# A change to a kernel

A Trainium2 kernel in raw Bass. Each change is traced through the code before it is run; then its result is given, and at the end why.

## The inputs

From the reference program:

~~~python
D_MODEL = 1024
BATCH = 1
SEQ = 512
DEPTH = 1
N_META = 16
D_MIX = 2 * D_MODEL
D_SSD = D_MIX // 2
SSD_HEAD_DIM = 64
SSD_HEADS = D_SSD // SSD_HEAD_DIM
SSD_GROUPS = 2
SSD_HEADS_PER_GROUP = SSD_HEADS // SSD_GROUPS
SSD_STATE = 128
SSD_CONV = 4
SSD_CHUNK = 256
D_XBC = D_SSD + 2 * SSD_GROUPS * SSD_STATE
D_S5 = D_MIX - D_SSD
S5_GROUP_WIDTH = 16
S5_GROUPS = D_S5 // S5_GROUP_WIDTH
S5_STATE = 64
D_FF = 4 * D_MODEL
D_IN_PROJ = D_SSD + D_XBC + SSD_HEADS + D_S5
NORM_EPS = 1e-5
DT_MIN = 0.001
DT_MAX = 0.1
_first_inputs = first_inputs
_narrow_inputs = first_inputs
DEPTH_2 = 2
CTX_LEN = 256
GRID_W = 64
CONV_DIM = 512
CONV_K = 31
NA_HEADS = 8
HEAD_DIM = 64
NA_DIM = NA_HEADS * HEAD_DIM
NA_KH_MAX = 8
NA_KW = 16
ROPE_THETA = 10000.0
FFN_DIM = 2816
FFN_CONV_K = 3
N_BRANCH = 2
EPS = 1e-6
GLU_END = 2 * CONV_DIM
QKV_END = GLU_END + 3 * NA_DIM
IN_DIM = QKV_END + N_BRANCH * D_MODEL
_drawn_inputs = setup_inputs
def setup_inputs(seed=0):
    out = dict(first_inputs(seed))
    for name, value in second_inputs(seed + 1).items():
        if name != "x":
            out[name + "_2"] = value
    return out
def setup_inputs(seed=0):
    import zlib
    import numpy as np
    out = dict(_drawn_inputs(seed))
    spreads = {}
    factors = {'lam_re': 6.675,
     'ctx_2': 2.748,
     'norm1_g_2': 8.0,
     'conv_dw_b_2': 8.0,
     'conv_ln_g_2': 8.0,
     'conv_ln_b_2': 8.0,
     'na_rpb_2': 8.0,
     'norm2_g_2': 6.392,
     'ffn_dw_b_2': 6.896,
     'final_norm_g_2': 2.837}
    for name, (base, spread) in spreads.items():
        noise = np.random.default_rng([zlib.crc32(name.encode()), seed]).standard_normal(out[name].shape)
        drawn = base * np.exp(spread * noise) if base else spread * noise
        out[name] = jnp.asarray(drawn.astype(out[name].dtype))
    for name, factor in factors.items():
        out[name] = (out[name] * factor).astype(out[name].dtype)
    return out
~~~

## The kernel

This version passes the check below. Parts that the changes do not touch are left out, as marked.

~~~python
import math
import numpy as np
import concourse.bass as bass
import concourse.mybir as mybir
from concourse.alu_op_type import AluOpType as ALU
F32 = mybir.dt.float32
F32R = mybir.dt.float32r
ACT = mybir.ActivationFunctionType
AX = mybir.AxisListType
P = 128
DM = 1024
NT = DM // P
SEQ, N_META = 512, 16
# ... lines 14 to 27 left out
CONV, KTAP = 512, 31
PADT = KTAP // 2
# ... lines 30 to 36 left out
R = 4
CREDIT = 4
U_U, U_DT, U_XBC, U_Z = 0, 8, 9, 21
U_OUT1, U_GLU, U_OUT2, U_FF = 29, 37, 53, 61
N_B1 = U_FF + 4 * 16
N_ADA = 2 * 48
U_ADA = U_GLU + R
N_LAYER = 20 + 24 + 8 + 16 + 8 + 16 + 8 + 12 + 8
N_UNITS = N_B1 + 3 * N_LAYER + 8
# ... lines 46 to 48 left out
def vec_layout():
    at = 0
    for name, n in ([("g_mix", 8), ("cw0", 12), ("cw1", 12), ("cw2", 12), ("cw3", 12), ("cb", 12),
                     ("dtb", 1), ("alog", 1), ("dskip", 8), ("g_ssd", 8), ("b_glu", 16), ("g_s5", 8),
                     ("g_mlp", 8), ("g_final", 8), ("gf2", 8), ("c", 16), ("eps5", 1), ("eps6", 1), ("halfpi", 1), ("one", 1)]
                    + [(f"{n}{l}", k) for l in range(2) for n, k in
                       (("bada", 48), ("n1", 8), ("n2", 8), ("dw", 4 * KTAP), ("dwb", 4), ("lng", 4), ("lnb", 4),
# ... lines 56 to 62 left out
class Steps:
    def __init__(self, sem, names, first=0):
        self.sem, self.names, self.n = sem, names, len(names)
        self.first, self.taken = first, 0
    def part(self, passes):
        s = Steps(self.sem, self.names, self.taken)
        self.taken += passes
# ... lines 70 to 72 left out
    def past(self, step, i=0, back=0):
        return (i + (self.first + CREDIT - back)) * self.n + self.names.index(step) + 1
def build(nc, A, out):
    base, K = 16640, 1024
    def at(name, shape, offset, dt=F32):
        assert base + offset + int(np.prod(shape[1:])) * 4 <= 229368, name
        return nc.alloc_sbuf_tensor_at(name, shape, dt, offset=base + offset, align_bytes=4)
# ... lines 80 to 87 left out
    whi = at("whi", [P, R, 8, P], 16 * K, F32R)
    wlo = at("wlo", [P, R, 8, P], 32 * K, F32R)
    O_H, O_HC, O_X = 48 * K, 64 * K, 72 * K
    res = at("res", [P, NT, SEQ], O_H)
    resc = at("resc", [P, NT, CTX], O_HC)
    XB = NT * TM * 4
    xhi = at("xhi", [P, NT, TM], O_X, F32R)
    xlo = at("xlo", [P, NT, TM], O_X + XB, F32R)
    O_HH = O_X + 2 * XB
    O_HL = O_HH + 16 * K
    hhi = at("hhi", [P, NT, SEQ], O_HH, F32R)
    hlo = at("hlo", [P, NT, SEQ], O_HL, F32R)
    O_C = O_HL + 16 * K
# ... lines 101 to 107 left out
    O_KC = O_M + 832 + 256
    kctx = at("kctx", [P, 4, CTX], O_KC)
    vctx = at("vctx", [P, 2, CONV], O_KC + 4 * K)
    SC = O_KC + 8 * K
    ps = nc.alloc_psum_tensor("ps", [P, 8, 512], F32)
# ... lines 113 to 120 left out
    def col(name, k=0):
        return vec[:, bass.ds(VEC[name][0] + k, 1)]
    def colr(name, n, k=0):
        return vec[:, VEC[name][0] + k:VEC[name][0] + k + n]
# ... lines 125 to 128 left out
    acc_free = [sem(f"acc_free{s}") for s in range(R)]
# ... lines 130 to 136 left out
    def loop(eng, n, body):
        if n == 1:
            body(0)
        else:
            with eng.Fori(0, n) as i:
                body(i)
# ... lines 143 to 146 left out
    def split_hi(act, g, i=0, rb=0):
        if g >= N_UNITS:
# ... lines 149 to 153 left out
    def split_lo(pool, g, i=0, rb=0):
        if g >= N_UNITS:
# ... lines 156 to 159 left out
    def pool_units(pool, U, n, per=4):
        def body(i):
            for j in range(per):
                split_lo(pool, U + j + R, i, per // R)
        loop(pool, n, body)
    def act_units(act, U, n, per=4):
# ... lines 166 to 168 left out
        loop(act, min(n, (N_UNITS - R - U) // per), body)
    def pe_unit(pe, g, i, rb, xh, xl, T, nk=8, ready=None, dual=False, wide=False, c0=0):
        s, rnd = slot(g, i, rb)
        pe.wait_ge(lo_done[s], raw_round(g if g < U_GLU else g + R, i, rb) + (1 if g < U_GLU else 0))
        pe.wait_ge(acc_free[s], rnd + 1)
        parts = [(s, 0, T)] if not wide else [(2 * s, 0, T)] if T <= 512 else [(2 * s, 0, HALF), (2 * s + 1, HALF, TM)]
        last = None
        for kt in range(nk):
            if ready is not None:
# ... lines 178 to 188 left out
    def read_out(g, i=0, rb=0, back=0):
        return slot(g, i, rb)[1] + 2 - back
    def all_freed(eng, U):
        for s in range(R):
            eng.wait_ge(acc_free[s], (U - 1 - s) // R + 2 if U > s else 1)
    NS = SC + 32 * K
# ... lines 195 to 202 left out
    def norm_act(act, n, src, T, eps, ready=None, split=True, shift=None, dst=None):
        for kt in range(NT):
            if ready is not None:
# ... lines 206 to 211 left out
        act.activation(flat(o, T), ps[:, 6:8, 0:HALF] if T > 512 else ps[:, 7, 0:T], ACT.Sqrt,
                                  bias=col(eps)).then_inc(n_root.sem, 1)
        if split:
            for kt in range(NT):
                act.wait_ge(n_t.sem, n_t.past("t", hi_before[n] + kt))
                b = shift(kt) if shift else 0.0
                act.activation((dst or (xhi, xlo))[0][:, kt, 0:T], ntt[:, kt % 2, 0:T], ACT.Identity, bias=b).then_inc(n_hi.sem, 1)
# ... lines 219 to 226 left out
    def norm_dve(dve, n, src, T, gain, split=True, shift=None, dst=None):
# ... lines 228 to 237 left out
        dve.reciprocal(r, r)
# ... lines 239 to 268 left out
    xin = at("xin", [P, NT, TM], O_HH)
    cin = at("cin", [P, 2, 3 + TM + 1], O_HH)
    cac = at("cac", [P, 2, TM], O_HH + 8 * (TM + 4))
    zs = at("zs", [P, NT, SEQ], O_HL)
    uT = at("uT", [P, NT, TM], SC)
    xbc = at("xbc", [P, XBC_TILES, NCH * CHUNK], SC + 4 * NT * TM)
# ... lines 275 to 281 left out
    s_conv = steps("conv", "conv")
# ... lines 283 to 295 left out
    def proj_act(act):
        def u_body(i):
            for j in range(4):
                s, rnd = slot(U_U + j, i, 1)
                act.wait_ge(unit_done[s], rnd + 2)
                act.activation(flat(uT[:, i * 4 + j], TM), acc(s, TM), ACT.Copy).then_inc(acc_free[s], 1)
# ... lines 302 to 305 left out
        act.activation(flat(dtx[:, :], TM), ps[0:16, 2 * s:2 * s + 2, 0:HALF], ACT.Identity, bias=col("dtb")[0:16]).then_inc(acc_free[s], 1)
        act.activation(sp1[:, 0:1], col("alog")[0:16], ACT.Exp).then_inc(s_dta.sem, 1)
        split_hi(act, U_DT + R)
        act.wait_ge(s_dtd.sem, s_dtd.past("absneg"))
        act.activation(dty[:, :], dty[:, :], ACT.Exp)
        act.drain()
        act.activation(dty[:, :], dty[:, :], ACT.Ln, bias=1.0).then_inc(s_dta.sem, 1)
        act.wait_ge(s_cz, 1)
        def x_body(i):
            for j in range(4):
# ... lines 316 to 318 left out
                act.wait_ge(s_conv.sem, s_conv.past("conv", m, 2))
                act.activation(flat(cin[:, j % 2, 3:3 + TM], TM), acc(s, TM), ACT.Copy).then_inc(acc_free[s], 1)
                split_hi(act, U_XBC + j + R, i, 1)
                act.wait_ge(s_conv.sem, s_conv.past("conv", m))
                act.activation(xbc[:, m, FRONT:], cac[:, j % 2], ACT.Silu).then_inc(s_xbc.sem, 1)
        loop(act, 3, x_body)
        def z_body(i):
            for j in range(4):
                s, rnd = slot(U_Z + j, i, 1)
                act.wait_ge(unit_done[s], rnd + 2)
                act.activation(zs[:, i * 4 + j], acc(s, SEQ), ACT.Silu).then_inc(acc_free[s], 1)
                split_hi(act, U_Z + j + R, i, 1)
        loop(act, 2, z_body)
    def proj_dve(dve):
# ... lines 333 to 335 left out
        dve.wait_ge(acc_free[U_DT % R], U_DT // R + 2)
# ... lines 337 to 347 left out
        def body(i):
            for j in range(4):
                m = i * 4 + j
                dve.wait_ge(acc_free[(U_XBC + j) % R], read_out(U_XBC + j, i, 1))
                dve.wait_ge(s_xbc.sem, s_xbc.past("x", m, 2))
                o = cac[:, j % 2]
                dve.tensor_scalar(o, cin[:, j % 2, 0:TM], col("cw0", m), col("cb", m), ALU.mult, ALU.add)
                for k in range(1, 4):
                    dve.drain()
                    ins = dve.scalar_tensor_tensor(o, cin[:, j % 2, k:k + TM], col(f"cw{k}", m), o, ALU.mult, ALU.add)
# ... lines 358 to 369 left out
    def ada_dve(dve):
        for l in range(2):
            b = colr(f"bada{l}", 48).unsqueeze(2).to_broadcast([P, 48, 2])
            dve.tensor_tensor(mod[:, l], mod[:, l], b, ALU.add)
        dve.drain()
        for l in range(2):
            for k, off in ((0, 8), (1, 32)):
                g = colr(f"n{k + 1}{l}", 8).unsqueeze(2).to_broadcast([P, 8, 2])
# ... lines 378 to 390 left out
    ce = at("ce", [P, 16, CHUNK], O_H + 8 * K)
    eb = at("eb", [P, 16, CHUNK], O_HH)
# ... lines 393 to 397 left out
    def ssd_pe(pe):
        all_freed(pe, U_OUT1)
        def body(c):
# ... lines 401 to 412 left out
            for h in range(16):
                last = pe.matmul(bc[:, h], ident[0:16, h:h + 1].to_broadcast([16, P]), ads[:, 0], start=True, stop=True)
# ... lines 415 to 427 left out
    def ssd_act(act):
        def body(c):
            act.wait_ge(d_p.sem, d_p.past("bc", c))
            act.wait_ge(d_v.sem, d_v.past("state", c, 1))
            act.activation(eb[:, :], bc, ACT.Exp).then_inc(d_a.sem, 1)
            act.wait_ge(d_v.sem, d_v.past("dl", c))
            act.activation(wd[:, :], wd[:, :], ACT.Exp).then_inc(d_a.sem, 1)
            act.activation(dte[:, :], dte[:, :], ACT.Exp).then_inc(d_a.sem, 1)
        loop(act, NCH, body)
    def ssd_pool(pool):
        def body(c):
# ... lines 439 to 441 left out
            for g in range(2):
                h = slice(8 * g, 8 * g + 8)
                ins = pool.tensor_tensor(ce[:, h], eb[:, h], xc[:, 10 + g].unsqueeze(1).to_broadcast([P, 8, CHUNK]), ALU.mult)
            ins.then_inc(d_g.sem, 1)
        loop(pool, NCH, body)
    def ssd_dve(dve):
# ... lines 448 to 451 left out
        def body(c):
            t = bass.ds(c * CHUNK, CHUNK)
# ... lines 454 to 462 left out
            dve.tensor_tensor(cbm[:, :], ps[:, 3, 0:256].rearrange("p (a b) -> p a b", a=2),
                                      tri.unsqueeze(1).to_broadcast([P, 2, CHUNK]), ALU.mult).then_inc(d_v.sem, 1)
            dve.drain()
            dve.tensor_tensor(xdt[:, :], ps[:, 0:2].rearrange("p a (h d) -> p (a h) d", d=HEAD),
                                      adt[:, 1].unsqueeze(2).to_broadcast([P, 16, HEAD]), ALU.mult).then_inc(d_v.sem, 1)
# ... lines 468 to 473 left out
            dve.tensor_tensor(xe[:, :], xdt[:, :], dte[:, :].unsqueeze(2).to_broadcast([P, 16, HEAD]), ALU.mult).then_inc(d_v.sem, 1)
            for g in range(2):
                h = slice(8 * g, 8 * g + 8)
                ins = dve.tensor_tensor(wd[:, h], wd[:, h], cbm[:, g].unsqueeze(1).to_broadcast([P, 8, CHUNK]), ALU.mult)
            ins.then_inc(d_v.sem, 1)
            dve.wait_ge(d_p.sem, d_p.past("y", c))
            for m in range(8):
                ins = dve.scalar_tensor_tensor(Y[:, m, t], xc[:, m], col("dskip", m),
# ... lines 482 to 484 left out
            dve.tensor_tensor(st[:, :], st[:, :], eb[:, :, CHUNK - 1:].to_broadcast([P, 16, HEAD]), ALU.mult)
# ... lines 486 to 495 left out
    def add_pe(pe, U, n, xh, xl, T, nk=8, ready=None):
        if ready is not None:
# ... lines 498 to 500 left out
    def add_dve(dve, U, n, dst, T, gate=None):
        def body(i):
            for j in range(4):
# ... lines 504 to 507 left out
                if gate is None:
# ... lines 509 to 511 left out
                ins.then_inc(acc_free[s], 1)
        loop(dve, n, body)
        dve.drain()
    Z1, Z2, ZB = O_HC, SC + 4 * NT * TM, O_KC
# ... lines 516 to 560 left out
    def s5_param_act(act):
        act.wait_ge(s_5in, 48)
        act.wait_ge(s_yg.sem, s_yg.past("gated"))
        act.activation(q(LS), q(LS), ACT.Exp).then_inc(e_pa.sem, 1)
        act.wait_ge(e_pv.sem, e_pv.past("ls"))
        act.activation(q(MG), q(X1), ACT.Exp)
        act.activation(q(M8), q(X1), ACT.Exp, scale=8.0).then_inc(e_pa.sem, 1)
        act.wait_ge(e_pv.sem, e_pv.past("angle"))
        act.activation(q(SN), q(RR), ACT.Sin)
        act.activation(q(CN), q(Q1), ACT.Sin, bias=col("halfpi"), scale=-1.0).then_inc(e_pa.sem, 1)
    def s5_param_dve(dve):
# ... lines 572 to 602 left out
        dve.reciprocal(q(DEN), q(DEN))
# ... lines 604 to 614 left out
        wide = lambda x: x.unsqueeze(2).to_broadcast([P, NPAIR, 16])
        cmul(dve, bbar[:, 0], bbar[:, 1], (bc5[:, 0], bc5[:, 1]), (wide(q(CR)), wide(q(CI))), ta, tb)
        for a, n in ((1, 1), (2, 2), (4, 4)):
            ta, tb = (t[:, 0:n * NPAIR].rearrange("p (a b) -> p a b", a=n) for t in (t1, t2))
            b = tuple(pw[:, r, a].unsqueeze(1).to_broadcast([P, n, NPAIR]) for r in range(2))
# ... lines 620 to 627 left out
        while n < NB:
            m = min(n, NB - n)
            for c0 in range(0, m, 16):
                w = min(16, m - c0)
                ta, tb = (t[:, 0:NPAIR * w].rearrange("p (a b) -> p a b", a=NPAIR) for t in (t1, t2))
                b = tuple(q(E8 + r).unsqueeze(2).to_broadcast([P, NPAIR, w]) for r in range(2))
# ... lines 634 to 639 left out
    def s5_dve(dve):
        def body(i):
            pr = bass.ds(i * 4, 4)
# ... lines 643 to 646 left out
            pk = tuple(pw[:, r, 0:8, pr].rearrange("p k q -> p q k").unsqueeze(3).to_broadcast([P, 4, 8, 16]) for r in range(2))
            bb = tuple(bbar[:, r, pr].unsqueeze(2).to_broadcast([P, 4, 8, 16]) for r in range(2))
            cmul(dve, ba[:, 0], ba[:, 1], bb, pk, ta, tb)
            ta, tb = (t[:, 0:576].rearrange("p (q k h) -> p q k h", q=4, k=9) for t in (t1, t2))
            pk = tuple(pw[:, r, 0:9, pr].rearrange("p k q -> p q k").unsqueeze(3).to_broadcast([P, 4, 9, 16]) for r in range(2))
            cc = tuple(bc5[:, 2 + r, pr].unsqueeze(2).to_broadcast([P, 4, 9, 16]) for r in range(2))
# ... lines 653 to 671 left out
            dve.tensor_tensor(dd[:, :], ident[0:16, 0:16].unsqueeze(1).to_broadcast([16, 8, 16]),
                              d5[:, bass.ds(i * 8, 8)].unsqueeze(2).to_broadcast([16, 8, 16]), ALU.mult)
# ... lines 674 to 677 left out
            dve.tensor_copy(dec[:, :, 1:], pm[:, M8, pr].unsqueeze(2).to_broadcast([P, 4, NB - 1]))
# ... lines 679 to 711 left out
            dve.tensor_copy(mod[:, :].rearrange("p l m c -> p (l m c)")[:, bass.ds(i * 24, 24)], ps[:, 3, 0:24]).then_inc(s_ac, 1)
            dve.drain()
        loop(dve, NT, body)
    def s5_pe(pe):
        pe.wait_ge(s_m0, 1)
        all_freed(pe, U_GLU)
# ... lines 718 to 796 left out
    sgl = at("sgl", [P, 2, SEQ], SC + 16 * K)
    s5o = at("s5o", [P, NT, SEQ], SC)
    def pairs_pe(pe, U, n, xh, xl, T):
        loop(pe, n, lambda i: [pe_unit(pe, U + j, i, 1, xh, xl, T) for j in range(4)])
    def glu_act(act):
        act.wait_ge(f_v.sem, f_v.past("lo", NT - 1))
        def body(i):
            for j in range(2):
                split_hi(act, U_GLU + 2 * j + R, i, 1)
                s, rnd = slot(U_GLU + 2 * j + 1, i, 1)
                act.wait_ge(unit_done[s], rnd + 2)
                act.wait_ge(acc_free[(U_GLU + 2 * j) % R], read_out(U_GLU + 2 * j, i, 1, 1))
                act.activation(sgl[:, j], ps[:, s, :], ACT.Sigmoid, bias=col("b_glu", i * 2 + j + 8)).then_inc(acc_free[s], 1)
                split_hi(act, U_GLU + 2 * j + 1 + R, i, 1)
        loop(act, 4, body)
    def glu_dve(dve):
        def body(i):
            for j in range(2):
                s, rnd = slot(U_GLU + 2 * j, i, 1)
                dve.wait_ge(unit_done[s], rnd + 2)
                dve.wait_ge(acc_free[(U_GLU + 2 * j + 1) % R], read_out(U_GLU + 2 * j + 1, i, 1))
                ins = dve.scalar_tensor_tensor(s5o[:, i * 2 + j], ps[:, s, :], col("b_glu", i * 2 + j), sgl[:, j], ALU.add, ALU.mult)
                ins.then_inc(acc_free[s], 1)
            dve.drain()
        loop(dve, 4, body)
    rl = at("rl", [P, 2, SEQ], SC)
    m_v, m_h, m_l = steps("mlp_square", "v"), steps("mlp_hi", "hi"), steps("mlp_lo", "lo")
    rv = at("rv", [P, 2, SEQ], SC + 4 * K)
# ... lines 825 to 836 left out
    def mlp_act(act):
        act.wait_ge(n_hi.sem, n_hi.past("hi", hi_before[NORM["mlp"]] + NT - 1))
        def chunk(c):
            for m in range(8):
                s, rnd = slot(U_FF + m, c, 4)
                act.wait_ge(unit_done[s], rnd + 2)
                act.wait_ge(m_v.sem, m_v.past("v", c * 8 + m, 2))
                ins = act.activation(rl[:, m % 2], ps[:, s, :], ACT.Relu)
                ins.then_inc(acc_free[s], 1)
                split_hi(act, U_FF + m + R, c, 4)
                act.wait_ge(m_v.sem, m_v.past("v", c * 8 + m))
                act.activation(hhi[:, m], rv[:, m % 2], ACT.Copy).then_inc(m_h.sem, 1)
            for m in range(8):
                split_hi(act, U_FF + 8 + m + R, c, 4)
        loop(act, 4, chunk)
    def mlp_dve(dve):
        def chunk(c):
            for m in range(8):
                dve.wait_ge(acc_free[(U_FF + m) % R], read_out(U_FF + m, c, 4))
                dve.wait_ge(m_h.sem, m_h.past("hi", c * 8 + m, 2))
                dve.tensor_tensor(rv[:, m % 2], rl[:, m % 2], rl[:, m % 2], ALU.mult).then_inc(m_v.sem, 1)
                dve.wait_ge(m_h.sem, m_h.past("hi", c * 8 + m))
                dve.tensor_tensor(hlo[:, m], rv[:, m % 2], hhi[:, m].bitcast(F32), ALU.subtract).then_inc(m_l.sem, 1)
                if m % 2:
                    dve.drain()
            for m in range(8):
                s, rnd = slot(U_FF + 8 + m, c, 4)
                dve.wait_ge(unit_done[s], rnd + 2)
                ins = dve.tensor_tensor(res[:, m], res[:, m], ps[:, s, :], ALU.add)
                ins.then_inc(acc_free[s], 1)
            dve.drain()
        loop(dve, 4, chunk)
    qT = at("qT", [P, 4, SEQ], SC)
    kT = at("kT", [P, 4, 6 * P], SC + 8 * K)
# ... lines 871 to 878 stand in the diff
    kcs = at("kcs", [P, CTX], O_HL + 13 * K)
    raw = at("raw", [P, 2, SEQ], O_HL + 8 * K)
# ... lines 881 to 887 stand in the diff
    mlo = at("mlo", [P, NT, SEQ], SC + 16 * K, F32R)
    gt = at("gt", [P, 2 * NT, SEQ], SC)
    mv = at("mv", [P, 2, SEQ], SC + 40 * K)
# ... lines 891 to 898 stand in the diff
    class Pass:
        def __init__(self, key, layer, lat, U):
            self.key, self.l, self.lat, self.U = key, layer, lat, U
            self.bias0 = 64 * layer
            self.T = SEQ if lat else CTX
            self.res = res if lat else resc
            self.ci = 0 if lat else 1
            full, nu = self.U != U_KV, 4 * 2 * (4 if lat else 2)
            def s(name, *names, passes):
                if name not in shared:
                    shared[name] = steps(name, *names)
                return shared[name].part(passes if full or name[:3] in ("qk_", "v_r", "v_t", "v_d") else 0)
            nq = 8 if full else 4
            self.q_p = s("qk_rot", "rot", passes=nq if lat else 0)
            self.q_v = s("qk_done", "q", passes=nq)
            self.v_p, self.v_v = (
# ... lines 915 to 920 stand in the diff
                s(f"attn_{k}", k, passes=nu) for k in ("scores", "max", "exp", "turned", "copied", "values", "out"))
            self.o_p, self.o_a, self.o_v = (s(f"aout_{k}", k, passes=4) for k in ("t", "hi", "lo"))
            self.m_v, self.m_h = s("merge_v", "v", "lo", passes=8), s("merge_h", "hi", passes=8)
            self.f_a, self.f_v, self.f_h = (s("ffn_a", "a", "g", passes=22), s("ffn_v", "h", "lo", passes=22),
                                            s("ffn_s", "silu", "hi", passes=22))
        def src(self, kt):
            return self.res[:, kt, 0:self.T]
        def gain(self, k):
            return lambda kt: gm[:, self.l, k, kt, self.ci:self.ci + 1]
        def modv(self, part):
            return lambda kt: mod[:, self.l, bass.ds(part * 8 + kt, 1), self.ci]
        def norm(self, k):
            return NORM[f"{self.key}{'ab'[k]}"]
    def grid(ap):
        return ap.rearrange("p (r c) -> p c r", r=GH)
    def bycol(ap):
        return ap.rearrange("p (c r) -> p c r", r=GH)
    def inproj_pe(pe, p, glu=True):
        n0 = p.norm(0)
        for kt in range(NT):
            pe.wait_ge(n_lo.sem, n_lo.past("lo", hi_before[n0] + kt))
        if glu:
            loop(pe, 2, lambda i: [pe_unit(pe, p.U + j, i, 1, xhi, xlo, p.T) for j in range(4)])
        Uq, nq = (p.U + 8, 8) if glu else (p.U, 4)
        if glu:
            def qk(i):
                for j in range(4):
                    pe_unit(pe, Uq + j, i, 1, xhi, xlo, p.T)
                    if p.lat:
                        rotate(i, i * 4 + j, j)
            def rotate(i, m, j):
                pe.wait_ge(acc_free[(Uq + j) % R], read_out(Uq + j, i, 1))
                pe.wait_ge(p.q_v.sem, p.q_v.past("q", m, 2))
# ... lines 954 to 959 left out
        for j in range(4):
            pe_unit(pe, Uv + j, 0, 0, xhi, xlo, p.T)
            pe.wait_ge(acc_free[(Uv + j) % R], read_out(Uv + j))
# ... lines 963 to 967 left out
    def inproj_act(act, p, glu=True):
        T = p.T
        if glu:
            def gb(i):
                for j in range(2):
# ... lines 973 to 976 left out
                    act.wait_ge(acc_free[(p.U + 2 * j) % R], read_out(p.U + 2 * j, i, 1, 1))
                    act.activation(gs[:, j, 0:T], ps[:, s, 0:T], ACT.Sigmoid).then_inc(acc_free[s], 1)
                    split_hi(act, p.U + 2 * j + 1 + R, i, 1)
            loop(act, 2, gb)
            def qb(i):
                for j in range(4):
# ... lines 983 to 985 left out
                    act.wait_ge(p.q_v.sem, p.q_v.past("q", m, 2))
                    ins = act.activation(raw[:, j % 2, 0:T], ps[:, s, 0:T], ACT.Copy)
                    ins.then_inc(acc_free[s], 1)
# ... lines 989 to 991 left out
        else:
            for j in range(4):
                s, rnd = slot(p.U + j)
                act.wait_ge(unit_done[s], rnd + 2)
                if j >= 2:
                    act.wait_ge(p.q_v.sem, p.q_v.past("q", j - 2))
                ins = act.activation(raw[:, j % 2, 0:T], ps[:, s, 0:T], ACT.Copy)
                ins.then_inc(acc_free[s], 1)
                split_hi(act, p.U + j + R)
            Uv = p.U + 4
        for j in range(4):
# ... lines 1003 to 1008 left out
            ins.then_inc(acc_free[s], 1)
            split_hi(act, Uv + j + R)
    def inproj_dve(dve, p, glu=True):
        T = p.T
        if glu:
            dve.memset(ub[:, :, 0:PADT], 0.0)
            dve.memset(ub[:, :, PADT + T:2 * PADT + T], 0.0)
            def gb(i):
                for j in range(2):
# ... lines 1018 to 1020 left out
                    dve.wait_ge(acc_free[(p.U + 2 * j + 1) % R], read_out(p.U + 2 * j + 1, i, 1))
                    ins = dve.tensor_tensor(ub[:, m, PADT:PADT + T], ps[:, s, 0:T], gs[:, j, 0:T], ALU.mult)
                    ins.then_inc(acc_free[s], 1)
            loop(dve, 2, gb)
        if p.lat:
            for part, dst in ((0, qT), (1, kT)):
                def qb(j2, part=part, dst=dst):
                    for jj in range(2):
# ... lines 1029 to 1033 left out
                        dve.drain()
                        if part == 0:
                            ins = dve.tensor_tensor(bycol(dst[:, j]), grid(rt[:, 0]), grid(rt[:, 1]), ALU.add)
                        else:
                            for a in range(2):
                                o = dst[:, j, 4 * P * a:4 * P * a + 2 * P].rearrange("p (c r) -> p c r", r=GH)
                                c = slice(32 * a, 32 * a + 32)
                                ins = dve.tensor_tensor(o, grid(rt[:, 0])[:, c], grid(rt[:, 1])[:, c], ALU.add)
                            dve.drain()
                            for m_, (lo, hi) in MIX.items():
                                dve.tensor_copy(dst[:, j, m_ * P:m_ * P + 64], dst[:, j, lo * P:lo * P + 64])
                                ins = dve.tensor_copy(dst[:, j, m_ * P + 64:m_ * P + P], dst[:, j, hi * P + 64:hi * P + P])
                        ins.then_inc(p.q_v.sem, 1)
                        dve.drain()
                loop(dve, 2, qb)
        else:
            for m in range(8 if glu else 4):
                dve.wait_ge(acc_free[(p.U + (8 if glu else 0) + m) % R], read_out(p.U + (8 if glu else 0) + m))
                k = m - 4 if glu else m
                dve.tensor_copy(qT[:, m, 0:T] if k < 0 else kctx[:, k], raw[:, m % 2, 0:T]).then_inc(p.q_v.sem, 1)
        for j in range(4):
            dve.wait_ge(p.v_p.sem, p.v_p.past("t", j))
            v = ps[:, 6 + j % 2, 0:T].rearrange("p (b d) -> p b d", d=P)
            c = slice(j * P, (j + 1) * P)
            if p.lat:
                dve.tensor_copy(vT[:, 0:2, c], v[:, 0:2])
                ins = dve.tensor_copy(vT[:, 4:6, c], v[:, 2:4])
            else:
                ins = dve.tensor_copy(vctx[:, :, c], v)
            ins.then_inc(p.v_v.sem, 1)
        dve.drain()
        if p.lat:
            for m_, (lo, hi) in MIX.items():
# ... lines 1067 to 1083 stand in the diff
            dve.drain()
            ins = dve.tensor_tensor(a, a, co[:, m, 0:T], ALU.add)
        ins.then_inc(p.c_v.sem, 1)
        dve.wait_ge(p.c_p.sem, p.c_p.past("mu"))
        ins = dve.tensor_tensor(cn_(p), co[:, :, 0:T], ps[:, 7, 0:T].unsqueeze(1).to_broadcast([P, 4, T]), ALU.subtract)
        ins.then_inc(p.c_v.sem, 1)
        dve.wait_ge(p.c_a.sem, p.c_a.past("sq"))
        dve.tensor_tensor(a, lsq[:, 0, 0:T], lsq[:, 1, 0:T], ALU.add)
        for m in (2, 3):
            dve.drain()
            ins = dve.tensor_tensor(a, a, lsq[:, m, 0:T], ALU.add)
        ins.then_inc(p.c_v.sem, 1)
        dve.wait_ge(p.c_a.sem, p.c_a.past("root"))
        r = lrs[:, 0:T]
        dve.reciprocal(r, r)
        dve.drain()
        for m in range(4):
            ins = dve.scalar_tensor_tensor(lsq[:, m, 0:T], cn[:, m, 0:T], colr(f"lng{l}", 1, m), r, ALU.mult, ALU.mult)
        ins.then_inc(p.c_v.sem, 1)
        dve.wait_ge(p.c_a.sem, p.c_a.past("hi"))
        dve.tensor_tensor(hlo[:, 0:4, 0:T], cn_(p), hhi[:, 0:4, 0:T].bitcast(F32), ALU.subtract).then_inc(p.c_lo.sem, 1)
    def cn_(p):
        return cn[:, :, 0:p.T]
    def conv_act(act, p):
        T, l = p.T, p.l
        act.wait_ge(p.c_v.sem, p.c_v.past("cen"))
        act.activation(lsq[:, :, 0:T], cn_(p), ACT.Square).then_inc(p.c_a.sem, 1)
        act.wait_ge(p.c_p.sem, p.c_p.past("var"))
        act.activation(lrs[:, 0:T], ps[:, 7, 0:T], ACT.Sqrt, bias=col("eps6")).then_inc(p.c_a.sem, 1)
        act.wait_ge(p.c_v.sem, p.c_v.past("lo"))
        for m in range(4):
            ins = act.activation(cn[:, m, 0:T], lsq[:, m, 0:T], ACT.Silu, bias=colr(f"lnb{l}", 1, m))
        ins.then_inc(p.c_a.sem, 1)
        act.drain()
        act.activation(hhi[:, 0:4, 0:T], cn_(p), ACT.Copy).then_inc(p.c_a.sem, 1)
    def conv_pe(pe, p):
        T = p.T
        pe.wait_ge(p.c_v.sem, p.c_v.past("acc"))
        pe.matmul(ps[:, 7, 0:T], ones512, lmu[:, 0:T], start=True, stop=True).then_inc(p.c_p.sem, 1)
        pe.wait_ge(p.c_v.sem, p.c_v.past("t"))
        pe.matmul(ps[:, 7, 0:T], ones512, lmu[:, 0:T], start=True, stop=True).then_inc(p.c_p.sem, 1)
    def attn(p):
        return (4, SEQ, 4) if p.lat else (2, CTX, 2)
    def attn_pe(pe, p):
        nj, W, nb = attn(p)
        n = 2 * nj
        all_freed(pe, p.U + 20)
        def body(hp):
            pe.wait_ge(p.a_st.sem, p.a_st.past("st", hp))
            def scores(u):
                h, j = u // nj, u % nj
                d = slice(64 * h, 64 * h + 64)
                pe.wait_ge(p.a_exp.sem, p.a_exp.past("exp", hp * n + u, 2))
                qq = qst[d, j * P:(j + 1) * P]
                if p.lat:
                    w0 = WIN_AT[j] * P
                    pe.matmul(ps[:, 4 + u % 2, 0:2 * P], qq, kst[d, w0:w0 + 2 * P], start=True, stop=True)
                    last = pe.matmul(ps[:, 4 + u % 2, 2 * P:W], qq, kcs[d, :], start=True, stop=True)
                else:
                    last = pe.matmul(ps[:, 4 + u % 2, 0:W], qq, kcs[d, :], start=True, stop=True)
                last.then_inc(p.a_s.sem, 1)
            def turn(u):
                pe.wait_ge(p.a_exp.sem, p.a_exp.past("exp", hp * n + u))
                pe.wait_ge(p.a_pt.sem, p.a_pt.past("copied", hp * n + u, 2))
                for b in range(nb):
                    last = pe.transpose(ps[:, 6 + u % 2, b * P:(b + 1) * P], pex[:, u % 2, b * P:(b + 1) * P], ident)
                last.then_inc(p.a_turn.sem, 1)
            def values(u):
                h, j = u // nj, u % nj
                pe.wait_ge(p.a_pt.sem, p.a_pt.past("copied", hp * n + u))
                pe.wait_ge(p.a_out.sem, p.a_out.past("out", hp * n + u, 2))
                for b in range(nb):
                    c = bass.ds(hp * P + 64 * h, 64)
                    v = vctx[:, b - 2 if p.lat else b, c] if (not p.lat or b >= 2) else vT[:, WIN_AT[j] + b, c]
                    last = pe.matmul(ps[:, u % 2, 0:64], pT[:, u % 2, b * P:(b + 1) * P], v, start=b == 0, stop=b == nb - 1)
                last.then_inc(p.a_pv.sem, 1)
            scores(0)
            scores(1)
            for u in range(n + 1):
                if u < n:
                    turn(u)
                if u + 2 < n:
                    scores(u + 2)
                if u:
                    values(u - 1)
        pe.wait_ge(p.v_v.sem, p.v_v.past("v", 3))
        loop(pe, 4, body)
        for m in range(4):
            pe.wait_ge(p.a_out.sem, p.a_out.past("out", 4 * n - 1))
            if m >= 2:
                pe.wait_ge(p.o_v.sem, p.o_v.past("lo", m - 2))
            for j in range(nj):
                last = pe.transpose(ps[:, 6 + m % 2, j * P:(j + 1) * P], osb[:, j, m * P:(m + 1) * P], ident)
            last.then_inc(p.o_p.sem, 1)
        pe.wait_ge(p.o_v.sem, p.o_v.past("lo", 3))
    def attn_act(act, p):
        nj, W, nb = attn(p)
        n = 2 * nj
        act.wait_ge(p.v_p.sem, p.v_p.past("t", 3))
        def body(hp):
            if p.lat:
                act.wait_ge(p.a_max.sem, p.a_max.past("max", hp * n, 1))
# ... lines 1186 to 1194 stand in the diff
                    exps(u + 1)
                act.wait_ge(p.a_turn.sem, p.a_turn.past("turned", hp * n + u))
                act.wait_ge(p.a_pv.sem, p.a_pv.past("values", hp * n + u, 2))
                act.activation(pT[:, u % 2, 0:W], ps[:, 6 + u % 2, 0:W], ACT.Copy).then_inc(p.a_pt.sem, 1)
        loop(act, 4, body)
        for m in range(4):
            act.wait_ge(p.o_p.sem, p.o_p.past("t", m))
            src = ps[:, 6 + m % 2, 0:p.T]
            o = hhi[:, 4 + m, 0:p.T]
            act.activation(grid(o) if p.lat else o, bycol(src) if p.lat else src, ACT.Copy).then_inc(p.o_a.sem, 1)
# ... lines 1205 to 1210 stand in the diff
            if p.lat:
                dve.tensor_copy(kst[:, :], kT[:, hp])
            dve.tensor_copy(kcs[:, :], kctx[:, hp]).then_inc(p.a_st.sem, 1)
            if p.lat:
                dve.wait_ge(s_bias, p.bias0 + (hp + 1) * 16)
            def top(u):
                h, j = u // nj, u % nj
                dve.wait_ge(p.a_s.sem, p.a_s.past("scores", hp * n + u))
                dve.wait_ge(p.a_exp.sem, p.a_exp.past("exp", hp * n + u, 2))
                if p.lat:
# ... lines 1221 to 1235 stand in the diff
                if u + 2 < n:
                    top(u + 2)
                outp(u)
            dve.drain()
        loop(dve, 4, body)
        for m in range(4):
            dve.wait_ge(p.o_a.sem, p.o_a.past("hi", m))
            src = ps[:, 6 + m % 2, 0:p.T]
            o, h = hlo[:, 4 + m, 0:p.T], hhi[:, 4 + m, 0:p.T].bitcast(F32)
            if p.lat:
                o, h, src = grid(o), grid(h), bycol(src)
            dve.tensor_tensor(o, src, h, ALU.subtract).then_inc(p.o_v.sem, 1)
    def gates_pe(pe, p):
        pe.wait_ge(p.a_out.sem, p.a_out.past("out", 4 * 2 * attn(p)[0] - 1))
        loop(pe, 4, lambda i: [pe_unit(pe, p.U + 20 + j, i, 1, xhi, xlo, p.T) for j in range(4)])
    def gates_act(act, p):
        def body(i):
            for j in range(4):
                s, rnd = slot(p.U + 20 + j, i, 1)
                act.wait_ge(unit_done[s], rnd + 2)
                act.activation(gt[:, i * 4 + j, 0:p.T], ps[:, s, 0:p.T], ACT.Sigmoid).then_inc(acc_free[s], 1)
                split_hi(act, p.U + 20 + j + R, i, 1)
        loop(act, 4, body)
    def merge_pe(pe, p):
        pe.wait_ge(p.c_lo.sem, p.c_lo.past("lo"))
        loop(pe, 2, lambda i: [pe_unit(pe, p.U + 36 + j, i, 1, hhi, hlo, p.T, dual=True) for j in range(4)])
    def merge_act(act, p):
        def body(i):
            for j in range(4):
                m = i * 4 + j
                split_hi(act, p.U + 36 + j + R, i, 1)
                act.wait_ge(p.m_v.sem, p.m_v.past("v", m))
                act.activation(mhi[:, m, 0:p.T], mv[:, j % 2, 0:p.T], ACT.Copy).then_inc(p.m_h.sem, 1)
        loop(act, 2, body)
    def merge_dve(dve, p):
        T = p.T
        all_freed(dve, p.U + 36)
        def body(i):
            for j in range(4):
                m = i * 4 + j
                s, rnd = slot(p.U + 36 + j, i, 1)
                dve.wait_ge(unit_done[s], rnd + 2)
                gc, ga = gt[:, m, 0:T], gt[:, m + NT, 0:T]
                dve.tensor_tensor(gc, ps[:, s, 0:T], gc, ALU.mult)
                dve.tensor_tensor(ga, ps[:, s + R, 0:T], ga, ALU.mult).then_inc(acc_free[s], 1)
# ... lines 1281 to 1286 left out
    def ffn_units(p):
        U = p.U + 52
# ... lines 1289 to 1295 left out
        for U, D, t0, n in ffn_units(p):
# ... lines 1297 to 1300 left out
    def ffn_act(act, p):
        T, l = p.T, p.l
        for U, D, t0, n in ffn_units(p):
            def body(i):
                for j in range(2):
                    t = i * 2 + (t0 + j)
                    for k, name in enumerate("ag"):
# ... lines 1308 to 1310 left out
                        act.activation(fa[:, j, k, 0:T], ps[:, s, 0:T], ACT.Identity,
                                                 scale=col(f"fw1{l}", t + 22 * k), bias=col(f"fb{l}", t + 22 * k)).then_inc(p.f_a.sem, 1)
                        split_hi(act, U + 2 * j + k + R, i, 1)
                    act.wait_ge(acc_free[(U + 2 * j + 1) % R], read_out(U + 2 * j + 1, i, 1))
# ... lines 1315 to 1319 left out
    def ffn_dve(dve, p, last=False):
        T, l = p.T, p.l
        for U, D, t0, n in ffn_units(p):
            def body(i):
                for j in range(2):
                    t = i * 2 + (t0 + j)
                    for k, name in enumerate("ag"):
# ... lines 1327 to 1329 left out
                        dve.scalar_tensor_tensor(o[:, 1:T], ps[:, s, 0:T - 1], col(f"fw0{l}", t + 22 * k), o[:, 1:T], ALU.mult, ALU.add)
                        dve.drain()
                        ins = dve.scalar_tensor_tensor(o[:, 0:T - 1], ps[:, s, 1:T], col(f"fw2{l}", t + 22 * k), o[:, 0:T - 1], ALU.mult, ALU.add)
                        ins.then_inc(acc_free[s], 1)
# ... lines 1334 to 1340 left out
    passes = [Pass("c0", 0, False, N_B1), Pass("l0", 0, True, N_B1 + N_LAYER),
              Pass("c1", 1, False, U_KV), Pass("l1", 1, True, U_KV + 8)]
    assert N_UNITS == U_KV + 8 + N_LAYER
    added = {"c0b": N_B1 + 44, "c1a": N_B1 + N_LAYER - 8, "l0b": N_B1 + N_LAYER + 44,
# ... lines 1345 to 1347 left out
    def ready_of(name):
        def ready(eng, kt):
# ... lines 1350 to 1353 left out
            else:
                eng.wait_ge(acc_free[(added[name] + kt) % R], read_out(added[name] + kt))
        return ready
    def norm_all(eng, p, k):
        name = p.key + "ab"[k]
# ... lines 1359 to 1365 left out
    g1 = lambda name: (lambda kt: colr(name, 1, kt))
    rsrc = lambda kt: res[:, kt]
    with nc.Block() as setup:
        @setup.gpsimd
        def _(pool):
            for s in every_steps:
                s.credit(pool)
            for s in range(R):
                pool.nop().then_inc(unit_done[s], 1)
                pool.nop().then_inc(acc_free[s], 1)
            pool.nop().then_inc(f_d, 128)
    with nc.Block() as block:
        @block.sync
        def _(sp):
# ... lines 1380 to 1400 left out
            segment(U_ADA, U_ADA, N_B1 - U_ADA)
            segment(N_B1, N_B1, N_LAYER)
            segment(N_B1 + N_LAYER, N_B1, N_LAYER)
            segment(U_KV, N_B1 + N_LAYER + 12, 8)
            segment(U_KV + 8, N_B1 + N_LAYER, N_LAYER)
# ... lines 1406 to 1409 left out
        def _(pe):
# ... lines 1411 to 1421 left out
            pairs_pe(pe, U_GLU, 4, hhi, hlo, SEQ)
# ... lines 1423 to 1427 left out
            for p in passes:
                full = p.key != "c1"
# ... lines 1430 to 1441 left out
        def _(act):
            act.wait_ge(s_cst, 32)
            act.activation(cs[:, :], colr("c", 16).rearrange("p (k c) -> p k c", c=2), ACT.Silu).then_inc(s_cs, 1)
# ... lines 1445 to 1462 left out
            norm_act(act, NORM["s5"], lambda kt: s5o[:, kt], SEQ, "eps5", ready=lambda e, kt: e.wait_ge(acc_free[(U_GLU + 2 * kt) % R], read_out(U_GLU + 2 * kt)))
            act_units(act, U_OUT2, 2)
            norm_act(act, NORM["mlp"], rsrc, SEQ, "eps5", ready=lambda e, kt: e.wait_ge(acc_free[(U_OUT2 + kt) % R], read_out(U_OUT2 + kt)))
            mlp_act(act)
            norm_act(act, NORM["final1"], rsrc, SEQ, "eps5", ready=lambda e, kt: e.wait_ge(acc_free[(N_B1 - 8 + kt) % R], read_out(N_B1 - 8 + kt)), split=False)
            act.dma_start(resc[:, :], A["ctxT"]).then_inc(s_c, 16)
            for p in passes:
                full = p.key != "c1"
# ... lines 1471 to 1480 left out
            norm_act(act, NORM["final2"], rsrc, SEQ, "eps6", ready=lambda e, kt: e.wait_ge(acc_free[(N_UNITS - 8 + kt) % R], read_out(N_UNITS - 8 + kt)), split=False)
        @block.vector
        def _(dve):
# ... lines 1484 to 1486 left out
            proj_dve(dve)
            ssd_dve(dve)
            norm_dve(dve, NORM["ssd"], ysrc, SEQ, g1("g_ssd"), dst=(hhi, hlo))
            dve.wait_ge(s_x, 16)
            add_dve(dve, U_OUT1, 2, res, SEQ)
            s5_param_dve(dve)
            s5_dve(dve)
            ada_dve(dve)
            glu_dve(dve)
            norm_dve(dve, NORM["s5"], lambda kt: s5o[:, kt], SEQ, g1("g_s5"))
            add_dve(dve, U_OUT2, 2, res, SEQ)
            norm_dve(dve, NORM["mlp"], rsrc, SEQ, g1("g_mlp"))
            mlp_dve(dve)
            norm_dve(dve, NORM["final1"], rsrc, SEQ, g1("g_final"), split=False)
            dve.drain()
            for p in passes:
                full = p.key != "c1"
                norm_all("dve", p, 0)(dve)
                inproj_dve(dve, p, full)
                if full:
                    attn_dve(dve, p)
                    conv_dve(dve, p)
                    merge_dve(dve, p)
                    add_dve(dve, p.U + 44, 2, p.res, p.T, gate=p.modv(2))
                    norm_all("dve", p, 1)(dve)
                    ffn_dve(dve, p)
            norm_dve(dve, NORM["final2"], rsrc, SEQ, g1("gf2"), split=False)
        @block.gpsimd
        def _(pool):
            for g in range(R):
                split_lo(pool, g)
            pool_units(pool, U_U, 2)
            split_lo(pool, U_DT + R)
# ... lines 1520 to 1526 stand in the diff
    c[:, CONST["ident"]:][:, :P] = np.eye(P)
    c[:, CONST["ones"]:][:, :P] = 1 / DM
    c[:, CONST["ones512"]:][:, :P] = 1 / CONV
    c[:, CONST["tri"]:][:, :P] = i[:, None] <= i[None, :]
    r = np.zeros((P, P))
    for m in range(P):
        if m % 32 < 16:
            r[m + 16, m] = -1
        else:
            r[m - 16, m] = 1
    c[:, CONST["rot"]:][:, :P] = r
    half = DH // 2
    inv = (np.float32(10000.0) ** (-np.arange(0, half, 2, dtype=np.float32) / half)).astype(np.float32)
    t = np.arange(SEQ)
    pos = np.where((i % DH < half)[:, None], (t // GW)[None], (t % GW)[None]).astype(np.float32)
    ang = (pos * inv[i % 16][:, None]).astype(np.float32)
    c[:, CONST["cos"]:][:, :SEQ] = np.cos(ang)
    c[:, CONST["sin"]:][:, :SEQ] = np.sin(ang)
    c[0:16, CONST["keep"]:] = np.arange(NCH * CHUNK) % CHUNK != 0
    return c
def tiles(w):
    k, m = w.shape
    return w.reshape(k // P, P, m // P, P).transpose(2, 1, 0, 3)
def unit_stream(a):
    units = []
    def add(w):
        w = w.reshape(P, -1)
        if w.shape[1] < 8 * P:
            w = np.concatenate([w, np.zeros((P, 8 * P - w.shape[1]), w.dtype)], 1)
        units.append(w)
    w = a["w_in"][0]
    o_dt = DM + XBC_TILES * P
    dt = np.concatenate([w[:, o_dt:o_dt + 16], np.zeros((DM, P - 16), w.dtype)], 1)
# ... lines 1560 to 1576 left out
    assert len(units) == N_B1
    for l in range(2):
# ... lines 1579 to 1584 left out
        co, na = tiles(a["w_conv_out_2"][l]), tiles(a["w_na_out_2"][l])
        for m in range(20, 36):
            add(w[m])
        for m in range(NT):
            add(np.concatenate([co[m], na[m]], 1))
# ... lines 1590 to 1599 left out
def packed_vectors(a):
# ... lines 1601 to 1606 left out
    for name, key in (("g_mix", "g_mix"), ("cb", "conv_b"), ("g_ssd", "g_ssd"), ("b_glu", "b_glu"), ("g_s5", "g_s5"), ("g_mlp", "g_mlp")):
        put(name, a[key][0])
# ... lines 1609 to 1620 left out
    for l in range(2):
# ... lines 1622 to 1624 left out
        put(f"dw{l}", a["conv_dw_2"][l])
        put(f"dwb{l}", a["conv_dw_b_2"][l])
# ... lines 1627 to 1674 left out
~~~

## The check

Each version is built for the chip and then run in the instruction-level simulator with its race detector on. The run must end, and the outputs must be finite and agree with the reference within bounds. A version can fail by a data race, a semaphore race, a deadlock, NaN or inf, wrong values, a read of memory that it has not written, or a refusal by the build. The simulator fills memory that was never written with NaN and refuses most reads of bytes that still belong to an earlier tile. The race detector takes semaphore waits and drains, with what follows from them, as order. Queue order serves between TensorE's matmuls and transposes, except in the row-tile case below; on another engine it does not order a compute instruction's write after an earlier compute instruction's read, whatever the distance. It also counts as data races, when nothing orders them, two engines on one PSUM bank and 32-partition quadrant, reads included; two matmuls from different row tiles of one tiling mode into one bank and quadrant; and two Pool instructions in which different Q7 cores both read or both write the same 16 partitions, the cores being counted from each operand's start partition. A wait on an engine's compute instruction covers its earlier compute instructions. Most reads of SBUF or PSUM bytes last written under another tensor's name are refused, padding included.

## Change 1, to the kernel above

~~~diff
--- before.py
+++ after.py
@@ -871,8 +871,9 @@
     vT = at("vT", [P, 6, CONV], SC + 20 * K)
     pex = at("pex", [P, 2, SEQ], O_HH)
     pT = at("pT", [P, 2, SEQ], O_HH + 4 * K)
+    ct = at("ct", [P, SEQ], O_HL + 14 * K)
     osb = at("osb", [P, 4, CONV], SC + 40 * K + 768)
-    sm = at("sm", [P, 3, 2], SC + 48 * K + 768)
+    sm = at("sm", [P, 3, 4], SC + 48 * K + 768)
     biasb = at("biasb", [P, 2, 4, 2 * P], O_HH + 8 * K)
     qst = at("qst", [P, SEQ], O_HL + 8 * K)
     kst = at("kst", [P, 6 * P], O_HL + 10 * K)
@@ -881,7 +882,7 @@
     rt = at("rt", [P, 2, SEQ], O_HL + 12 * K)
     vraw = at("vraw", [P, 2, SEQ], O_HH + 8 * K)
     ub = at("ub", [P, 4, SEQ + 2 * PADT], SC + 32 * K)
-    co = at("co", [P, 4, SEQ], O_HH)
+    co = at("co", [P, 4, SEQ], O_HL)
     cn = at("cn", [P, 4, SEQ], SC + 32 * K)
     gs = at("gs", [P, 2, SEQ], O_HH + 8 * K)
     mhi = at("mhi", [P, NT, SEQ], SC, F32R)
@@ -891,8 +892,8 @@
     fa = at("fa", [P, 2, 2, SEQ], SC)
     fs = at("fs", [P, 2, 2, SEQ], SC + 8 * K)
     lsq = at("lsq", [P, 4, SEQ], SC + 40 * K)
-    lmu = at("lmu", [P, SEQ], O_HL)
-    lrs = at("lrs", [P, SEQ], O_HL + 2 * K)
+    lmu = at("lmu", [P, SEQ], O_HH)
+    lrs = at("lrs", [P, SEQ], O_HH + 2 * K)
     s_bias = sem("attn_bias_landed")
     shared = {}
     U_KV = N_B1 + 2 * N_LAYER
@@ -915,6 +916,7 @@
                 s("v_turned", "t", passes=4), s("v_done", "v", passes=4))
             self.c_v = s("conv_v", "acc", "cen", "t", "lo", passes=1)
             self.c_a, self.c_p = s("conv_a", "sq", "root", "y", "hi", passes=1), s("conv_p", "mu", "var", passes=1)
+            self.c_g = s("conv_taps", "conv", passes=KTAP - 1)
             self.c_lo = s("conv_lo", "lo", passes=1)
             self.a_st = s("attn_staged", "st", passes=4)
             self.a_s, self.a_max, self.a_exp, self.a_turn, self.a_pt, self.a_pv, self.a_out = (
@@ -1067,17 +1069,29 @@
                 dve.tensor_copy(vT[0:64, m_], vT[0:64, lo])
                 dve.tensor_copy(vT[64:P, m_], vT[64:P, hi])
             dve.drain()
+    def conv_pool(pool, p):
+        T, l = p.T, p.l
+        pool.wait_ge(acc_free[(p.U + 6) % R], read_out(p.U + 6))
+        pool.wait_ge(p.q_v.sem, p.q_v.past("q", 7))
+        for m in range(2):
+            pool.tensor_scalar(co[:, m, 0:T], ub[:, m, 0:T], colr(f"dw{l}", 1, m), colr(f"dwb{l}", 1, m), ALU.mult, ALU.add)
+        def tap(k):
+            for m in range(2):
+                o = co[:, m, 0:T]
+                pool.drain()
+                pool.tensor_tensor(ct[:, 0:T], ub[:, m, bass.ds(k + 1, T)], col(f"dw{l}", k * 4 + 4 + m).to_broadcast([P, T]), ALU.mult)
+                pool.drain()
+                ins = pool.tensor_tensor(o, o, ct[:, 0:T], ALU.add)
+            ins.then_inc(p.c_g.sem, 1)
+        loop(pool, KTAP - 1, tap)
+        pool.drain()
+    def conv_tap(dve, p, k):
+        for m in (2, 3):
+            o = co[:, m, 0:p.T]
+            dve.scalar_tensor_tensor(o, ub[:, m, bass.ds(k, p.T)], col(f"dw{p.l}", k * 4 + m), o, ALU.mult, ALU.add)
     def conv_dve(dve, p):
         T, l = p.T, p.l
-        for m in range(4):
-            dve.tensor_scalar(co[:, m, 0:T], ub[:, m, 0:T], col(f"dw{l}", m), col(f"dwb{l}", m), ALU.mult, ALU.add)
-        dve.drain()
-        def tap(k):
-            for m in range(4):
-                o = co[:, m, 0:T]
-                dve.scalar_tensor_tensor(o, ub[:, m, bass.ds(k + 1, T)], col(f"dw{l}", k * 4 + 4 + m), o, ALU.mult, ALU.add)
-            dve.drain()
-        loop(dve, KTAP - 1, tap)
+        dve.wait_ge(p.c_g.sem, p.c_g.past("conv", KTAP - 2))
         a = lmu[:, 0:T]
         dve.tensor_tensor(a, co[:, 0, 0:T], co[:, 1, 0:T], ALU.add)
         for m in (2, 3):
@@ -1186,9 +1200,9 @@
                 act.dma_start(biasb[:, :], A["attn_bias"][p.l, hp]).then_inc(s_bias, 16)
             def exps(u):
                 act.wait_ge(p.a_max.sem, p.a_max.past("max", hp * n + u))
-                act.wait_ge(p.a_out.sem, p.a_out.past("out", hp * n + u, 2))
-                act.activation(pex[:, u % 2, 0:W], ps[:, 4 + u % 2, 0:W], ACT.Exp, bias=sm[:, 0, u % 2:u % 2 + 1],
-                               accum_out=sm[:, 1, u % 2:u % 2 + 1]).then_inc(p.a_exp.sem, 1)
+                act.wait_ge(p.a_out.sem, p.a_out.past("out", hp * n + u, 4))
+                act.activation(pex[:, u % 2, 0:W], ps[:, 4 + u % 2, 0:W], ACT.Exp, bias=sm[:, 0, u % 4:u % 4 + 1],
+                               accum_out=sm[:, 1, u % 4:u % 4 + 1]).then_inc(p.a_exp.sem, 1)
             exps(0)
             for u in range(n):
                 if u + 1 < n:
@@ -1205,6 +1219,11 @@
     def attn_dve(dve, p):
         nj, W, nb = attn(p)
         n = 2 * nj
+        for m in (2, 3):
+            dve.tensor_scalar(co[:, m, 0:p.T], ub[:, m, 0:p.T], colr(f"dw{p.l}", 1, m), colr(f"dwb{p.l}", 1, m), ALU.mult, ALU.add)
+        for k in range(1, KTAP - 28):
+            dve.drain()
+            conv_tap(dve, p, k)
         def body(hp):
             dve.wait_ge(p.a_s.sem, p.a_s.past("scores", hp * n, 1))
             dve.tensor_scalar(qst[:, 0:p.T], qT[:, hp, 0:p.T], DH ** -0.5, None, ALU.mult)
@@ -1221,15 +1240,19 @@
                     w = ps[:, 4 + u % 2, 0:2 * P]
                     dve.tensor_tensor(w, w, biasb[:, h, j], ALU.add)
                     dve.drain()
-                dve.tensor_reduce(sm[:, 0, u % 2:u % 2 + 1], ps[:, 4 + u % 2, 0:W], AX.X, ALU.max, negate=True).then_inc(p.a_max.sem, 1)
+                dve.tensor_reduce(sm[:, 0, u % 4:u % 4 + 1], ps[:, 4 + u % 2, 0:W], AX.X, ALU.max, negate=True).then_inc(p.a_max.sem, 1)
             def outp(u):
                 h, j = u // nj, u % nj
                 dve.wait_ge(p.a_exp.sem, p.a_exp.past("exp", hp * n + u))
-                dve.reciprocal(sm[:, 2, u % 2:u % 2 + 1], sm[:, 1, u % 2:u % 2 + 1])
+                dve.reciprocal(sm[:, 2, u % 4:u % 4 + 1], sm[:, 1, u % 4:u % 4 + 1])
+                for k in range(u * 7 // n, (u + 1) * 7 // n):
+                    if k > u * 7 // n:
+                        dve.drain()
+                    conv_tap(dve, p, hp * 7 + (k + KTAP - 28))
                 dve.drain()
                 dve.wait_ge(p.a_pv.sem, p.a_pv.past("values", hp * n + u))
                 dve.tensor_scalar(osb[:, j, bass.ds(hp * P + 64 * h, 64)], ps[:, u % 2, 0:64],
-                                               sm[:, 2, u % 2:u % 2 + 1], None, ALU.mult).then_inc(p.a_out.sem, 1)
+                                               sm[:, 2, u % 4:u % 4 + 1], None, ALU.mult).then_inc(p.a_out.sem, 1)
             top(0)
             top(1)
             for u in range(n):
@@ -1520,7 +1543,14 @@
             pool_units(pool, U_XBC, 5)
             ssd_pool(pool)
             pool_units(pool, U_OUT1, 2)
-            pool_units(pool, U_GLU, (N_UNITS - R - U_GLU) // R)
+            pool_units(pool, U_GLU, (N_B1 - U_GLU) // R)
+            for p in passes:
+                if p.key == "c1":
+                    pool_units(pool, p.U, 2)
+                else:
+                    pool_units(pool, p.U, 5)
+                    conv_pool(pool, p)
+                    pool_units(pool, p.U + 20, 24 if p is passes[-1] else 25)
 def consts():
     c = np.zeros((P, NCONST), np.float32)
     i = np.arange(P)
~~~

### Trace

**Step 1, the hunks in order.**
- `ct`, 2 KiB at O_HL+14K, is new. `sm` grows from [3,2] to [3,4].
- `co` moves from O_HH to O_HL.
- `lmu` and `lrs` move from O_HL to O_HH and O_HH+2K.
- Semaphore `c_g` ("conv_taps", 30 passes) is new.
- `conv_pool` is new: Pool computes conv tiles 0 and 1 into `co[:, 0:2]` through `ct`. `conv_tap` does tiles 2 and 3 on DVE. `conv_dve` loses its taps and waits on `c_g`.
- `exps` waits `out` with back 4 instead of 2, and uses `sm` columns u % 4.
- `attn_dve` starts tiles 2 and 3 and spreads taps through `outp`, with `sm` columns u % 4.
- The Pool stream is cut into per-pass pieces with `conv_pool` in between.

**Step 2, bytes.** Relative to O_HL: `co` 0–8K, `raw` 8–12K, `qst` 8–10K, `kst` 10–13K, `kcs` 13–14K, `rt` 12–16K, `ct` 14–16K. `hlo` is [P, 8, 512] fp32 at O_HL, so tile m lies at 2m K: tiles 0–3 share `co`, tile 4 is 8–10K, tile 7 is 14–16K. Relative to O_HH: `pex` 0–4K, `pT` 4–8K, `biasb` 8–16K, and now `lmu` 0–2K, `lrs` 2–4K. `sm` is 48 bytes starting at SC+48K+768, where `osb` ends.

**Step 3, the Pool unit count.** Do the pieces still cover every unit? U_GLU = 37, N_B1 = 61+64 = 125, so the first piece has 22 trips and splits units 41 to 128. For c0, U = 125: 5 trips split U+4 to U+23, then 25 trips from U+20 split U+24 to U+123. N_LAYER is 120, so U+123 is l0's U+3. l0 (245) ends at 368, c1 (365) with 2 trips splits 369–376, and l1 (373) splits 377–396 and then 24 trips to 492. N_UNITS = 493. No gap and no repeat.

**Step 4, can Pool block?** `conv_pool` waits on `acc_free[(p.U + 6) % R]` and on `past("q", 7)`. Both come from in-projection, for which PE needs units up to U+15; these were split before `conv_pool`. Units U+20 to U+23 are split before it too, and U+24 on are wanted only from the gates on, after attention. `conv_pool` waits on nothing later, so no cycle.

**Step 5, Pool's inputs.** `ub` is written by DVE memsets and the `gb` product that increments `acc_free` of unit U+6; the later `q_v` wait covers all of them. `ct` lies over `rt[:, 1]`. In lat passes DVE reads `rt` before the instruction that increments `q`, and the wait for q 7 comes before any `ct` write. The start of the `ct` lifetime is therefore ordered.

**Step 6, within `conv_pool`.** Each `ct` product stands behind a drain, and each add behind another. Trip k = 0 reads `ub` from column 1 with weight column 4+m, and trip 29 from column 30 with 120+m. The 30 increments meet `past("conv", 29)`. All operands are in SBUF from partition 0, so each Q7 core keeps its own 16 partitions. The broadcast multiplies as a second tensor, as `ssd_pool` does with its broadcast.

**Step 7, DVE taps.** The start does taps 1 and 2; `outp` does hp*7+k+3 for k = 0 to 6, giving 3–9, 10–16, 17–23, 24–30. With n = 4 the ranges are 0–0, 1–2, 3–4, 5–6, and with n = 8 the first is empty. Is tap 3 ordered after tap 2, which has no drain directly behind it? Its `wait_ge(a_exp)` is met by an ACT instruction that waited on `a_max`, an increment later on DVE's queue than tap 2, and such a wait covers earlier instructions. Successive taps have a drain between them, so this is ordered.

**Step 8, the softmax slots.** With `out` relaxed to back 4, what protects `pex[:, u % 2]`? Before exps(u+1), ACT has passed `turned` for u−1 in the previous trip, so PE's read of that slot is over. `sm[:, 1, u % 4]` is overwritten four units later, after `out` of u−4, which follows the reciprocal and its drain. `sm[:, 0]` is protected by the `exp` wait in `top`. For u = 0 of the first pass the wait value is 1, and the credit is 4.

**Step 9, `lmu` and `lrs`.** DVE writes `lmu` after the last `outp`, whose `values` wait follows PE's last `turn`, so `pex` is dead. ACT overwrites `hhi[:, 0:4]` only after `c_v` "lo", past every `lmu` and `lrs` read. This closes.

**Step 10, the end of the `ct` lifetime.** Who next writes O_HL+14K? The tail of `attn_dve`: `o, h = hlo[:, 4 + m, 0:p.T], ...` and `dve.tensor_tensor(o, src, h, ALU.subtract)`. For m = 3 that is `hlo[:, 7]`, exactly 14–16K. In c0, T = 256, so both DVE's write and Pool's `ct[:, 0:T]` cover 14–15K; in lat passes it is all 2 KiB.

Does anything make DVE wait for Pool first? The DVE order is `attn_dve(dve, p)` then `conv_dve(dve, p)`, and the only `c_g` wait is the first line of `conv_dve`, one function too late. Before m = 3, DVE has waited on `v_p`, `a_s`, `a_exp`, `a_pv`, `s_bias` and `o_a`.

Could one of these carry Pool indirectly? `o_a` comes from ACT, which waited on `o_p`, `a_turn`, `a_pv`, `a_max` and `a_out`. PE in attention waited on `a_st`, `a_exp`, `a_pt`, `a_out`, `v_v`, `o_v` and `acc_free`. None is incremented by Pool inside or after `conv_pool`. The Pool increments that reach these engines come no later than `lo_done` of units up to U+23, all before `conv_pool`. `gates_pe` would meet `lo_done` of U+24, but it runs after attention.

So Pool's 60 `ct` writes and 60 reads stand unordered against DVE's write of `hlo[:, 7]`. The Trainium skill's architecture page says the engines run in parallel and meet only through semaphores, so no queue order helps.

**Step 11, the rest of O_HL.** `hlo[:, 4:7]` (8–14K) misses `co` and `ct`. `hlo[:, 0:4]` is written at the end of `conv_dve`, after the `c_g` wait and after `co` was read with waits between. `cn` and `lsq` over `ub` also come after `c_g`. Only tile 7 is exposed.

**Step 12, weighing.** One fault stands, and it needs no special schedule: on pass c0 the write of `hlo[:, 7]` and Pool's use of `ct` share bytes with no edge between them. If Pool is late, `ct` values can replace the low part that the merge matmul reads, or Pool can read bytes last written as `hlo`; those are consequences of the same missing order. The forecast is a data race between Pool and DVE on O_HL+14K, in the first pass that runs `conv_pool`.

Verdict before the run: it fails with a data race (chance of passing: 4 in 100).

### Result

The version failed with a data race.

~~~text
RaceCondition: Single-core race (core 0)
WRITE(hlo_57) without proper synchronization with prior op READ(ct_124) which is Pool instruction #273, but this WRITE is only synchronized with Pool instructions through #160.
Prior Instruction I-17837 :  PL TensorTensor out=[dt.float32@co_135_set:[[2048, 128], [1, 256]]] in=[dt.float32@co_135_set:[[2048, 128], [1, 256]], dt.float32@ct_124_set:[[512, 128], [1, 256]]] op=AluOpType.add 
Current Instruction I-13420 : DVE TensorTensor wait:S[aout_hi]>=8 out=[dt.float32r@hlo_57_set+3584:[[4096, 128], [1, 256]]] in=[dt.float32@ps_set+3584:[[4096, 128], [1, 256]], dt.float32@hhi_56_set+3584:[[4096, 128], [1, 256]]] op=AluOpType.subtract  update:S[aout_lo]++1
~~~

## Trying a fix

Step 10 found this fault. The current WRITE is the DVE subtract into hlo at offset 3584 = 7 × 512, its wait `aout_hi` ≥ 8 being credit 4 plus m = 3. The prior READ of ct is Pool #273; DVE was synchronized only through #160. DVE needs the `c_g` wait before that tail.

~~~diff
--- before.py
+++ after.py
@@ -1092,5 +1092,4 @@
     def conv_dve(dve, p):
         T, l = p.T, p.l
-        dve.wait_ge(p.c_g.sem, p.c_g.past("conv", KTAP - 2))
         a = lmu[:, 0:T]
         dve.tensor_tensor(a, co[:, 0, 0:T], co[:, 1, 0:T], ALU.add)
@@ -1262,4 +1261,5 @@
             dve.drain()
         loop(dve, 4, body)
+        dve.wait_ge(p.c_g.sem, p.c_g.past("conv", KTAP - 2))
         for m in range(4):
             dve.wait_ge(p.o_a.sem, p.o_a.past("hi", m))
~~~

The thirtieth `c_g` increment sits on Pool's last add, so the moved wait orders every `ct` access before `hlo[:, 7]` and still precedes the `co` sums in `conv_dve`. Pool's taps wait on nothing from attention, so no cycle arises. No bytes or counts change. The remaining risk is a second fault hidden behind the first, most likely in the lat passes with eight units per head pair, or in the new Pool broadcasts' values. Chance of passing: 85 in 100.

The patched version passed the check.

The run confirms that the wait placed ahead of the tail orders Pool's `ct` accesses before `hlo[:, 7]`; the patched version was not run on a chip. It cures the fault but also holds the writes of `hlo[:, 4:7]`, giving up their overlap with Pool's taps; a wait at m = 3 alone would do. The try's "credit 4 plus m = 3" gives 7; `past` adds 1 more for 8.

## Why change 1 failed

The rule is from the check's statement and the Trainium skill's architecture page: engines run in parallel and only semaphores order them, so a write on DVE needs a wait, direct or through another engine, that is met only after Pool's last use of the same bytes. Before the change the `hlo` write also stood, but `ct` did not exist and DVE ran the taps after attention. A chip would be exposed as well, since either engine may overwrite the other's data; not run.

The trace in hindsight. Step 10 decided it: tile 7 on 14–16K, the `c_g` wait "one function too late", and no indirect edge from Pool. The race showed in c0, as step 12 forecast. Recounted and holding: Pool's units 41–128, up to 368, 369–376, 377–396 and 397–492 in step 3, and taps 1–2 and 3–30 in step 7. The patched version, with that wait moved ahead of the tail, leaves the unit count, the `sm` slots and the move of `lmu` of steps 3, 8 and 9 without complaint from the checker. Step 10's remark on `lo_done` up to U+23 leans partly on the left-out bodies of `split_hi` and `split_lo`.

To carry over. When work moves to another engine with a new scratch buffer laid over an existing tensor, find every later writer of those exact bytes and check that a wait, direct or through another engine, puts each of them after the moved work's last use of the buffer; a wait that stands only before the result's reader may come too late.
